# A change to a kernel

A Trainium2 kernel in raw Bass. Each change is traced through the code before it is run; then its result is given, and at the end why.

## The inputs

From the reference program:

~~~python
D_MODEL = 1024
BATCH = 1
SEQ = 1024
DEPTH = 1
CONV_WIDTH = 3
D_CONV = D_MODEL
CONV_GROUPS = 16
RET_HEADS = 4
RET_QK_DIM = D_MODEL // RET_HEADS
RET_V_DIM = 2 * D_MODEL // RET_HEADS
D_RET_QK = RET_HEADS * RET_QK_DIM
D_RET_V = RET_HEADS * RET_V_DIM
CHUNK = 128
ROPE_BASE = 10000.0
EPS = 1e-6
SPLITS = (D_CONV, D_CONV, D_CONV, D_CONV, D_RET_QK, D_RET_QK, D_RET_V, D_RET_V, D_MODEL, D_MODEL)
D_IN = sum(SPLITS)
kernel_name = "hybrid_shortconv_retention_gated_merge"
_drawn_inputs = setup_inputs
def setup_inputs(seed: int = 0) -> dict:
    key = jax.random.key(seed)
    ks = jax.random.split(key, 10)
    f32 = jnp.float32
    x = jax.random.normal(ks[0], (BATCH, SEQ, D_MODEL), f32)
    norm_g = 1.0 + 0.01 * jax.random.normal(ks[1], (DEPTH, D_MODEL), f32)
    w_in = jax.random.normal(ks[2], (DEPTH, D_MODEL, D_IN), f32) * D_MODEL ** -0.5
    conv_w = jax.random.normal(ks[3], (DEPTH, CONV_WIDTH, D_CONV), f32) * CONV_WIDTH ** -0.5
    conv_b = 0.01 * jax.random.normal(ks[4], (DEPTH, D_CONV), f32)
    w_a_out = jax.random.normal(ks[5], (DEPTH, D_CONV, D_MODEL), f32) * D_CONV ** -0.5
    w_b_out = jax.random.normal(ks[6], (DEPTH, D_RET_V, D_MODEL), f32) * D_RET_V ** -0.5
    w_o = jax.random.normal(ks[7], (DEPTH, D_MODEL, D_MODEL), f32) * D_MODEL ** -0.5
    final_g = 1.0 + 0.01 * jax.random.normal(ks[8], (D_MODEL,), f32)
    return {"x": x, "norm_g": norm_g, "w_in": w_in, "conv_w": conv_w, "conv_b": conv_b,
            "w_a_out": w_a_out, "w_b_out": w_b_out, "w_o": w_o, "final_g": final_g}
def setup_inputs(seed=0):
    import zlib
    import numpy as np
    out = dict(_drawn_inputs(seed))
    spreads = {}
    factors = {'norm_g': 6.154, 'conv_b': 200.0, 'final_g': 200.0, 'w_b_out': 8.0}
    for name, (base, spread) in spreads.items():
        noise = np.random.default_rng([zlib.crc32(name.encode()), seed]).standard_normal(out[name].shape)
        drawn = base * np.exp(spread * noise) if base else spread * noise
        out[name] = __import__('jax').numpy.asarray(drawn.astype(out[name].dtype))
    for name, factor in factors.items():
        out[name] = (out[name] * factor).astype(out[name].dtype)
    return out
~~~

## The kernel

This version passes the check below. Parts that the changes do not touch are left out, as marked.

~~~python
from contextlib import ExitStack
import numpy as np
import concourse.bass as bass
from concourse import mybir
F32 = mybir.dt.float32
F32R = mybir.dt.float32r
BF16 = mybir.dt.bfloat16
ACT = mybir.ActivationFunctionType
ALU = mybir.AluOpType
P = 128
D = 1024
T = 1024
KT = D // P
TT = T // P
BANK = 512
BANKS = 8
BLOCK = 1024
HEADS = 4
QK = D // HEADS
DQ = QK // P
V = 2 * D // HEADS
ET = V // P
CHUNK = P
EPS = 1e-6
HALF = T // 2
# ... lines 26 to 55 stand in the diff
    freq = (10000.0 ** (-(np.arange(0, QK, 2, dtype=np.float32) / np.float32(QK)).astype(np.float64)))
# ... lines 57 to 69 left out
    return rope, table.astype(np.float32), np.eye(P, dtype=np.float32)
# ... lines 71 to 77 stand in the diff
        return stack.enter_context(nc.sbuf_tensor(name, shape, dt))
    def sem(name):
        return held.enter_context(nc.semaphore(name))
    w_hi = sb(held, "w_hi", [P, RING, BLOCK], F32R)
    w_lo = sb(held, "w_lo", [P, RING, BLOCK], F32R)
    w_raw = sb(held, "w_raw", [P, RAW, BLOCK], F32)
    ident = sb(held, "ident", [P, P], F32)
# ... lines 85 to 88 left out
    rms_var, rms_scale, minus_half = (small[:, n * TT:(n + 1) * TT] for n in range(3))
    square_sum = small[:, 3 * TT:4 * TT]
    eps = small[:, 4 * TT:4 * TT + 1]
# ... lines 92 to 109 stand in the diff
            with ExitStack() as s2:
                u_pad = sb(s2, "u_pad", [P, T + CONV - 1], F32)
# ... lines 112 to 116 left out
        with ExitStack() as s:
# ... lines 118 to 123 left out
            state_hi = sb(s, "state_hi", [P, 2, DQ * V], F32R)
            state_lo = sb(s, "state_lo", [P, 2, DQ * V], F32R)
# ... lines 126 to 129 left out
            with ExitStack() as s2:
                rope_sb = sb(s2, "rope_sb", [P, 2, T], F32)
                turn_1 = sb(s2, "turn_1", [P, T], F32)
# ... lines 133 to 153 stand in the diff
        table[:, 0:P], table[:, P:P + 1], table[:, P + 1:P + 2], table[:, P + 2:P + 3], table[:, P + 3:P + 4])
    raw_in = [sem(f"raw_in{n}") for n in range(RAW)]
    hi_ready = sem("hi_ready")
    parts_ready = sem("parts_ready")
    block_done = sem("block_done")
# ... lines 159 to 178 stand in the diff
    mixed_out = sem("mixed_out")
    rope_in = sem("rope_in")
    turn_step = sem("turn_step")
# ... lines 182 to 188 stand in the diff
    state_ready = sem("state_ready")
    o_square_ready = sem("o_square_ready")
    o_var_ready = sem("o_var_ready")
# ... lines 192 to 197 stand in the diff
    merged_ready = sem("merged_ready")
# ... lines 199 to 202 left out
    last_square_ready = sem("last_square_ready")
# ... lines 204 to 209 stand in the diff
    def pair(j):
        return psum[:, 2 * j:2 * j + 2, :].rearrange("p b n -> p (b n)")
    block = held.enter_context(nc.Block())
    @block.sync
    def _(sp):
        def load_block(b, offset):
# ... lines 216 to 246 stand in the diff
        with sp.Fori(0, KT // 2) as i:
# ... lines 248 to 251 left out
                    sp.dma_start(mixed_a_d[2 * i + j // 2], mixed_a[:, j // 2, :]).then_inc(mixed_out, 16)
# ... lines 253 to 282 stand in the diff
            if half:
# ... lines 284 to 290 left out
            with sp.Fori(0, YB_BLOCKS // RING - 1) as i:
                for j in range(RING):
# ... lines 293 to 302 stand in the diff
                if first + YB_BLOCKS + k + RAW + 2 < STREAM:
                    load_block(0, first + YB_BLOCKS + k)
# ... lines 305 to 326 stand in the diff
            pool.wait_ge(o_square_ready, TT * h + (n + 1))
            nc.gpsimd.tensor_tensor(v, square_sum[:, n % 2:n % 2 + 1], eps, ALU.add)\
                .then_inc(o_var_ready, 1)
            pool.wait_ge(o_var_ready, 2 * TT * h + (2 * n + 1))
# ... lines 331 to 354 stand in the diff
            n = offset
# ... lines 356 to 387 stand in the diff
            act.wait_ge(conv_step, CONV_STEPS * c + 3)
            nc.scalar.activation(u_pad[:, CONV - 1:], pair(0), ACT.Copy).then_inc(pair_read[0], 1)
            split_hi(4 * c, CONV_0 + 3)
            split_hi(4 * c, CONV_0 + 4)
            act.wait_ge(block_done, 4 * c + (RING + CONV_0 + 3))
            act.wait_ge(conv_step, CONV_STEPS * c + 4)
            nc.scalar.activation(gate_zb[:, :], pair(2), ACT.Sigmoid).then_inc(sig_c_ready, 1)
# ... lines 395 to 421 left out
        with act.Fori(0, HEADS) as h:
            for j in range(4):
                split_hi(HEAD_BLOCKS * h, HEAD_0 + j + 2)
                if j % 2:
                    for d, part in enumerate((turn_1, turn_2)):
                        dst = (q_hi, k_hi)[j // 2]
                        act.wait_ge(turn_step, 2 * TURN_STEPS * h + (TURN_STEPS * (1 + j // 2) + (3, 5)[d]))
                        nc.scalar.activation(dst[:, d, :], part[:, :], ACT.Copy).then_inc(turn_hi_ready, 1)
            for s in range(4):
                split_hi(HEAD_BLOCKS * h, HEAD_0 + 4 + s + 2)
            for t in range(TT):
# ... lines 433 to 460 stand in the diff
            nc.scalar.activation(o_hi[:, e % RING, :], o_raw[:, e % RING, :], ACT.Copy).then_inc(o_hi_ready, 1)
        split_o_hi(0, 0)
        split_o_hi(0, 1)
        for half in range(2):
            first, e0 = LAST_0 + half * HALF_BLOCKS, half * YB_BLOCKS
# ... lines 466 to 474 left out
            for k in range(KT):
                act.wait_ge(merged_ready, half * KT + k + 1)
                if half and k == 0:
                    act.wait_ge(block_done, RING + LAST_0 + HALF_BLOCKS)
                nc.scalar.activation(m_hi[:, k, :], merged[:, k, :], ACT.Copy).then_inc(m_hi_ready, 1)
                if first + YB_BLOCKS + k + 2 < STREAM:
                    split_hi(0, first + YB_BLOCKS + k + 2)
                if half == 0 and k >= OUT_BLOCKS - 2:
                    split_o_hi(0, YB_BLOCKS + k - (OUT_BLOCKS - 2))
            for t in range(OUT_TILES):
                act.wait_ge(pair_read[t], last_read(t, half, 3))
                if half or t:
                    act.wait_ge(last_square_ready, half * OUT_TILES + t)
                nc.scalar.activation(unused_last[:, :], result[:, t, :], ACT.Square,
                                     accum_out=square_sum[:, t % 2:t % 2 + 1]).then_inc(last_square_ready, 1)
    @block.vector
    def _(dve):
        def split_lo(b, offset):
            n = offset
# ... lines 494 to 530 stand in the diff
# ... lines 531 to 535 left out
            dve.wait_ge(pair_read[0], c + (READ_CONV + 1))
            dve.wait_ge(block_done, 4 * c + (RING + CONV_0 + 2))
# ... lines 538 to 598 left out
        def score(h, n):
# ... lines 600 to 609 left out
            nc.vector.tensor_tensor(score_lo[:, n % 2, :], at[:, 0:P], score_hi[:, n % 2, :].bitcast(F32),
                                    ALU.subtract).then_inc(pair_read[0], 1)
        def new_state(h, n):
            for b in (2, 3):
                dve.wait_ge(bank_full[b], full_head(b, h, 1 + n))
            if n == 0:
                made = nc.vector.tensor_copy(state[:, :], pair(1))
            else:
# ... lines 618 to 631 stand in the diff
# ... lines 632 to 640 left out
# ... lines 641 to 666 stand in the diff
                split_lo(0, first + j + 2)
            dve.wait_ge(gates_back, 32 * (half + 1))
            n0 = half * KT
            def gated(k):
                if k < BANKS - 1:
                    dve.wait_ge(bank_full[k], full_last(k, half, 0))
# ... lines 673 to 691 left out
            for k in range(1, KT):
                add_mixed(k)
                if first + YB_BLOCKS + k + 1 < STREAM:
                    split_lo(0, first + YB_BLOCKS + k + 1)
# ... lines 696 to 701 stand in the diff
            dve.wait_ge(final_in, 16)
            def add_x(t):
                dve.wait_ge(bank_full[2 * t], full_last(2 * t, half, 1))
                if t < OUT_TILES - 1:
                    dve.wait_ge(bank_full[2 * t + 1], full_last(2 * t + 1, half, 1))
# ... lines 707 to 720 left out
    def _(pe):
        def product(dst, left, right, start, stop, l=slice(None), r=slice(None)):
            (l_hi, l_lo), (r_hi, r_lo) = left, right
# ... lines 724 to 736 stand in the diff
                    last = product(psum[:, 2 * j + part, :], (w_hi[:, slot, w], w_lo[:, slot, w]),
                                   (hi[:, k, t], lo[:, k, t]), k == 0, k == KT - 1)
            last.then_inc(block_done, 1)
        def row_blocks(b, n, read):
            for s in range(4):
                pe.wait_ge(parts_ready, b + (n + s + 1))
                slot = (n + s) % RING
                for kk in range(2):
                    k = 2 * s + kk
                    for t in range(TT):
                        if k == 0 and t % 2 == 0:
                            pe.wait_ge(pair_read[t // 2], read(t // 2))
                        rows, c = slice(t * P, (t + 1) * P), slice(kk * V, (kk + 1) * V)
                        last = product(psum[:, t, :], (h_hi[:, k, rows], h_lo[:, k, rows]),
                                       (w_hi[:, slot, c], w_lo[:, slot, c]), k == 0, k == KT - 1)
                        if k == KT - 1 and t < BANKS - 1:
# ... lines 753 to 781 stand in the diff
            return slice(n * P, (n + 1) * P)
        def scores(h, n):
            bank = n % 2
            pe.wait_ge(pair_read[0], head_read(0, h, 3 + max(n - 1, 0)))
            for d in range(DQ):
                last = product(psum[:, bank, 0:P], (k_hi[:, d, chunk(n)], k_lo[:, d, chunk(n)]),
# ... lines 788 to 801 left out
        def rows(h, n):
# ... lines 803 to 807 left out
            if n:
                pe.wait_ge(state_ready, (TT - 1) * h + n)
                for d in range(DQ):
                    c = slice(d * V, (d + 1) * V)
                    last = product(psum[:, bank, :], (q_hi[:, d, chunk(n)], q_lo[:, d, chunk(n)]),
                                   (state_hi[:, (n - 1) % 2, c], state_lo[:, (n - 1) % 2, c]), False, d == DQ - 1)
# ... lines 814 to 820 stand in the diff
            last.then_inc(bank_full[bank], 1)
        pe.wait_ge(ident_ready, 1)
        with pe.Fori(0, HEADS) as h:
            for j in range(4):
                channel_block(HEAD_BLOCKS * h, HEAD_0 + j, j, head_read(j, h, 0), h_hi, h_lo)
            row_blocks(HEAD_BLOCKS * h, HEAD_0 + 4, lambda j: head_read(j, h, 1))
# ... lines 827 to 832 stand in the diff
            for n in range(TT):
# ... lines 834 to 836 left out
                if n + 1 < TT - 1:
# ... lines 838 to 844 stand in the diff
            pe.wait_ge(o_ready, 4 * i + (half * YB_BLOCKS + e + 1))
# ... lines 846 to 855 left out
        for half in range(2):
# ... lines 857 to 880 left out
def weight_stream(w_in, w_a, w_b, w_o):
    def channels(w, c0):
        return w[:, c0:c0 + P].reshape(KT, P, P).transpose(1, 0, 2).reshape(P, BLOCK)
    def columns(w, c0):
        return [w[2 * s * P:(2 * s + 2) * P, c0:c0 + V].reshape(2, P, V).transpose(1, 0, 2).reshape(P, BLOCK)
                for s in range(4)]
# ... lines 887 to 894 stand in the diff
        blocks += [channels(w_in, ga0 + d * P), channels(w_a, d * P)]
# ... lines 896 to 901 stand in the diff
# ... lines 902 to 904 left out
    rope, table, identity = constants()
# ... lines 906 to 909 left out
        "columns": np.ascontiguousarray(np.concatenate([a.reshape(KT, P).T for a in per_tile], axis=1)),
# ... lines 911 to 923 left out
~~~

## The check

Each version is built for the chip and then run in the instruction-level simulator with its race detector on. The run must end, and the outputs must be finite and agree with the reference within bounds. A version can fail by a data race, a semaphore race, a deadlock, NaN or inf, wrong values, a read of memory that it has not written, or a refusal by the build. The simulator fills memory that was never written with NaN and refuses most reads of bytes that still belong to an earlier tile. The race detector takes semaphore waits and drains, with what follows from them, as order. Queue order serves between TensorE's matmuls and transposes, except in the row-tile case below; on another engine it does not order a compute instruction's write after an earlier compute instruction's read, whatever the distance. It also counts as data races, when nothing orders them, two engines on one PSUM bank and 32-partition quadrant, reads included; two matmuls from different row tiles of one tiling mode into one bank and quadrant; and two Pool instructions in which different Q7 cores both read or both write the same 16 partitions, the cores being counted from each operand's start partition. A wait on an engine's compute instruction covers its earlier compute instructions. Most reads of SBUF or PSUM bytes last written under another tensor's name are refused, padding included.

## Change 1, to the kernel above

~~~diff
--- before.py
+++ after.py
@@ -26,30 +26,34 @@
 CONV = 3
 RING = 4
 RAW = 2
-GB_BLOCKS, SILU_BLOCKS, CONV_BLOCKS, MIX_BLOCKS = KT, 4 * HEADS, 4 * KT, 2 * KT
-HEAD_BLOCKS, YB_BLOCKS, OUT_BLOCKS = 8, HEADS * ET, KT
-SILU_0 = GB_BLOCKS
-CONV_0 = SILU_0 + SILU_BLOCKS
+X_RING = 4
+GB_BLOCKS, CONV_BLOCKS, MIX_BLOCKS = KT, 4 * KT, 2 * KT
+HEAD_BLOCKS, YB_BLOCKS, OUT_BLOCKS = 8 + ET, HEADS * ET, KT
+SILU_0 = 8
+CONV_0 = GB_BLOCKS
 MIX_0 = CONV_0 + CONV_BLOCKS
 HEAD_0 = MIX_0 + MIX_BLOCKS
 LAST_0 = HEAD_0 + HEADS * HEAD_BLOCKS
 HALF_BLOCKS = YB_BLOCKS + OUT_BLOCKS
 STREAM = LAST_0 + 2 * HALF_BLOCKS
 READ_GB = 1
-READ_SILU = READ_GB + GB_BLOCKS // 4
-READ_CONV = READ_SILU + 2 * HEADS
+READ_CONV = READ_GB + GB_BLOCKS // 4
 READ_MIX = READ_CONV + KT
 READ_HEAD = READ_MIX + MIX_BLOCKS // 4
 RET_READS = [TT, TT - 1, TT, TT]
+HEAD_READS = [n + 4 for n in RET_READS]
+SILU_PAIR = [3, 0, 1, 2]
 def head_read(j, h, n):
-    return (3 + RET_READS[j]) * h + (READ_HEAD + n)
+    return HEAD_READS[j] * h + (READ_HEAD + n)
 def ret_read(j, h, n):
-    return head_read(j, h, 3 + n + 1)
+    return head_read(j, h, (4 if j == 3 else 3) + n + 1)
+def silu_reads(m):
+    return 4 if m == 0 else HEAD_READS[SILU_PAIR[m]]
 def last_read(j, half, n):
-    return READ_HEAD + HEADS * (3 + RET_READS[j]) + 3 * half + n
+    return READ_HEAD + HEADS * HEAD_READS[j] + 3 * half + n
 def full_head(bank, h, n):
     uses = [4, 4, TT - 1, TT - 1, 4, 4, 4, 4][bank]
-    return uses * h + n if bank == 7 else (1 + uses) * h + (HEADS + n + 1)
+    return uses * h + n if bank == 7 else (1 + uses) * h + (n + 1)
 def full_last(bank, half, n):
     return full_head(bank, HEADS, 0) + 2 * half + n
 def constants():
@@ -71,7 +75,7 @@
 def build(nc, x_t, x_rows, columns, weights, final_g, rope, head_table, identity, out):
     gate_b_d = nc.dram_tensor("gate_b_scratch", (KT, P, T), F32, kind="Internal").ap()
     mixed_a_d = nc.dram_tensor("mixed_a_scratch", (KT, P, T), F32, kind="Internal").ap()
-    silu_d = nc.dram_tensor("silu_scratch", (HEADS, TT, P, V), F32, kind="Internal").ap()
+    silu_d = nc.dram_tensor("silu_scratch", (HEADS * ET, P, T), F32, kind="Internal").ap()
     o_d = nc.dram_tensor("o_scratch", (2, HEADS * ET, P, HALF), F32, kind="Internal").ap()
     held = ExitStack()
     def sb(stack, name, shape, dt):
@@ -92,18 +96,19 @@
     psum = held.enter_context(nc.psum_tensor("psum", [P, BANKS, BANK], F32))
     def g_col(k):
         return cols[:, k:k + 1]
+    with ExitStack() as s:
+        rows_raw = sb(s, "rows_raw", [P, TT, D], F32)
+        diagonal = sb(s, "diagonal", [P, TT, P], F32)
+        ones = sb(s, "ones", [P, P], F32)
     with ExitStack() as upper:
         h_hi = sb(upper, "h_hi", [P, KT, T], F32R)
         h_lo = sb(upper, "h_lo", [P, KT, T], F32R)
         with ExitStack() as s:
-            x_raw = sb(s, "x_raw", [P, KT, T], F32)
-            squares = sb(s, "squares", [P, KT, T], F32)
-            ones = sb(s, "ones", [P, P], F32)
-            diagonal = sb(s, "diagonal", [P, TT, P], F32)
-        with ExitStack() as s:
+            xg_hi = sb(s, "xg_hi", [P, KT, T], F32R)
+            xg_lo = sb(s, "xg_lo", [P, KT, T], F32R)
+            x_raw = sb(s, "x_raw", [P, X_RING, T], F32)
             gate_b = sb(s, "gate_b", [P, 4, T], F32)
-            sig_z = sb(s, "sig_z", [P, TT, V], F32)
-            silu_z = sb(s, "silu_z", [P, TT, V], F32)
+            factors = sb(s, "factors", [P, T], F32)
         with ExitStack() as s:
             y_hi = sb(s, "y_hi", [P, KT, T], F32R)
             y_lo = sb(s, "y_lo", [P, KT, T], F32R)
@@ -133,21 +138,22 @@
                 turn_2 = sb(s2, "turn_2", [P, T], F32)
             with ExitStack() as s2:
                 state = sb(s2, "state", [P, DQ * V], F32)
-                silu_in = sb(s2, "silu_in", [P, 2, V], F32)
                 o_t = sb(s2, "o_t", [P, 2, ET, P], F32)
                 o_rows = sb(s2, "o_rows", [P, V], F32)
                 table = sb(s2, "table", [P, P + 4], F32)
                 unused = sb(s2, "unused", [P, V], BF16)
+                silu_z = sb(s2, "silu_z", [P, T], F32)
     with ExitStack() as last:
-        o_raw = sb(last, "o_raw", [P, RING, HALF], F32)
-        o_hi = sb(last, "o_hi", [P, RING, HALF], F32R)
-        o_lo = sb(last, "o_lo", [P, RING, HALF], F32R)
         m_hi = sb(last, "m_hi", [P, KT, HALF], F32R)
         m_lo = sb(last, "m_lo", [P, KT, HALF], F32R)
         merged = sb(last, "merged", [P, KT, HALF], F32)
+        result = sb(last, "result", [P, 4, D], F32)
+        o_raw = sb(last, "o_raw", [P, RING, HALF], F32)
+        silu_raw = sb(last, "silu_raw", [P, RING, HALF], F32)
+        o_hi = sb(last, "o_hi", [P, RING, HALF], F32R)
+        o_lo = sb(last, "o_lo", [P, RING, HALF], F32R)
         gate_b_in = sb(last, "gate_b_in", [P, KT, HALF], F32)
         mixed_in = sb(last, "mixed_in", [P, KT, HALF], F32)
-        result = sb(last, "result", [P, 4, D], F32)
         final_sb = sb(last, "final_sb", [P, D], F32)
         unused_last = sb(last, "unused_last", [P, D], BF16)
     decay, key_decay, xi_mean, xi, chunk_decay = (
@@ -159,20 +165,23 @@
     bank_full = [sem(f"bank_full{b}") for b in range(BANKS)]
     pair_read = [sem(f"pair_read{j}") for j in range(BANKS // 2)]
     consts_in = sem("consts_in")
-    x_in = [sem(f"x_in{k}") for k in range(KT)]
+    ident_in = sem("ident_in")
+    x_in = [sem(f"x_in{n}") for n in range(X_RING)]
+    rows_in = [sem(f"rows_in{t}") for t in range(TT)]
     pool_consts = sem("pool_consts")
     ident_ready = sem("ident_ready")
+    xg_hi_ready = sem("xg_hi_ready")
+    xg_ready = sem("xg_ready")
     squares_ready = sem("squares_ready")
-    sums_full = sem("sums_full")
+    var_ready = sem("var_ready")
     rms_ready = sem("rms_ready")
     diag_ready = sem("diag_ready")
-    rms_full = sem("rms_full")
+    factors_full = sem("factors_full")
     h_scaled = sem("h_scaled")
     h_hi_ready = sem("h_hi_ready")
-    h_ready = sem("h_ready")
+    h_ready = [sem(f"h_ready{n}") for n in range(2)]
+    gate_b_ready = sem("gate_b_ready")
     gate_b_out = sem("gate_b_out")
-    sig_z_ready = sem("sig_z_ready")
-    silu_out = sem("silu_out")
     sig_c_ready = sem("sig_c_ready")
     conv_step = sem("conv_step")
     y_ready = sem("y_ready")
@@ -182,7 +191,8 @@
     turn_hi_ready = sem("turn_hi_ready")
     v_hi_ready = sem("v_hi_ready")
     table_in = sem("table_in")
-    silu_back = [sem(f"silu_back{n}") for n in range(2)]
+    sig_z_ready = sem("sig_z_ready")
+    silu_out = sem("silu_out")
     score_made = sem("score_made")
     score_hi_ready = sem("score_hi_ready")
     state_hi_ready = sem("state_hi_ready")
@@ -192,6 +202,9 @@
     o_scale_ready = sem("o_scale_ready")
     o_out = [sem(f"o_out{n}") for n in range(2)]
     o_back = [sem(f"o_back{n}") for n in range(RING)]
+    first_back = sem("first_back")
+    silu_back = [sem(f"silu_back{n}") for n in range(RING)]
+    o_gated = sem("o_gated")
     o_hi_ready = sem("o_hi_ready")
     o_ready = sem("o_ready")
     gates_back = sem("gates_back")
@@ -204,6 +217,7 @@
     last_var_ready = sem("last_var_ready")
     last_scale_ready = sem("last_scale_ready")
     result_ready = sem("result_ready")
+    first_out = sem("first_out")
     result_out = sem("result_out")
     CONV_STEPS, TURN_STEPS = 5, 6
     OUT_TILES = HALF // P
@@ -216,31 +230,45 @@
             n = offset + RAW + 2
             sp.wait_ge(parts_ready, b + (n - RAW + 1))
             sp.dma_start(w_raw[:, n % RAW, :], weights[b + n]).then_inc(raw_in[n % RAW], 16)
-        sp.sem_inc(gate_b_out, 4 * 16)
-        sp.sem_inc(silu_out, TT * 16)
+        sp.sem_inc(silu_out, 16)
         sp.sem_inc(mixed_out, 2 * 16)
         for n in range(2):
             sp.sem_inc(o_out[n], 16)
-        sp.dma_start(x_raw[:, 0, :], x_t[0]).then_inc(x_in[0], 16)
-        sp.dma_start(ident[:, :], identity).then_inc(consts_in, 16)
+        def load_x(n):
+            sp.dma_start(x_raw[:, n % X_RING, :], x_t[n % KT]).then_inc(x_in[n % X_RING], 16)
+        def load_rows(t):
+            sp.dma_start(rows_raw[:, t, :], x_rows[t]).then_inc(rows_in[t], 16)
+        load_x(0)
         sp.dma_start(cols[:, :], columns).then_inc(consts_in, 16)
-        for k in range(1, KT):
-            sp.dma_start(x_raw[:, k, :], x_t[k]).then_inc(x_in[k], 16)
-        for n in range(RAW):
-            sp.dma_start(w_raw[:, n, :], weights[n]).then_inc(raw_in[n], 16)
-        for n in range(2):
-            load_block(0, n - 2)
-        with sp.Fori(0, GB_BLOCKS // 4) as i:
-            for j in range(4):
-                load_block(4 * i, j)
-                sp.wait_ge(pair_read[j], i + (READ_GB + 1))
-                sp.dma_start(gate_b_d[4 * i + j], gate_b[:, j, :]).then_inc(gate_b_out, 16)
-        with sp.Fori(0, HEADS) as g:
-            for s in range(4):
-                load_block(4 * g, SILU_0 + s)
-            for t in range(TT):
-                sp.wait_ge(pair_read[t // 2], 2 * g + (READ_SILU + t % 2 + 1))
-                sp.dma_start(silu_d[g, t], silu_z[:, t, :]).then_inc(silu_out, 16)
+        sp.dma_start(w_raw[:, 0, :], weights[0]).then_inc(raw_in[0], 16)
+        for k in range(1, X_RING):
+            load_x(k)
+        for k in range(X_RING, KT):
+            sp.wait_ge(xg_ready, k - X_RING + 1)
+            load_x(k)
+        sp.dma_start(w_raw[:, 1, :], weights[1]).then_inc(raw_in[1], 16)
+        sp.dma_start(ident[:, :], identity).then_inc(ident_in, 16)
+        for t in range(TT // 2):
+            load_rows(t)
+        load_block(0, -2)
+        for t in range(TT // 2, TT):
+            load_rows(t)
+        load_block(0, -1)
+        for k in range(X_RING):
+            sp.wait_ge(xg_ready, k + X_RING + 1)
+            load_x(KT + k)
+        load_block(0, 0)
+        for k in range(X_RING, KT):
+            sp.wait_ge(h_ready[k % 2], (k - X_RING) // 2 + 1)
+            load_x(KT + k)
+        for b in range(GB_BLOCKS):
+            if b:
+                load_block(0, b)
+            if b < 4:
+                sp.wait_ge(gate_b_ready, b + 1)
+            else:
+                sp.wait_ge(pair_read[b - 4], READ_GB + 2)
+            sp.dma_start(gate_b_d[b], gate_b[:, b % 4, :]).then_inc(gate_b_out, 16)
         with sp.Fori(0, KT) as c:
             for j in range(4):
                 load_block(4 * c, CONV_0 + j)
@@ -253,30 +281,41 @@
         with sp.Fori(0, HEADS) as h:
             for n in range(2):
                 sp.wait_ge(o_out[n], 64 * h + 16)
+            sp.wait_ge(silu_out, 64 * h + 16)
             sp.wait_ge(mixed_out, (2 + KT) * 16)
             sp.dma_start(rope_sb[:, :, :], rope.rearrange("c p t -> p c t")).then_inc(rope_in, 16)
-            for j in range(HEAD_BLOCKS):
+            def store_silu(m):
+                j = SILU_PAIR[m]
+                sp.wait_ge(pair_read[j], head_read(j, h, silu_reads(m)))
+                sp.dma_start(silu_d[ET * h + m], silu_z[:, :]).then_inc(silu_out, 16)
+            def store_o(n):
+                sp.wait_ge(pair_read[3], ret_read(3, h, n))
+                at = (n % 4) * P
+                sp.dma_start(o_d[n // 4].rearrange("(h e) p c -> h p e c", e=ET)[h, :, :, at:at + P],
+                             o_t[:, n % 2, :, :]).then_inc(o_out[n % 2], 16)
+            for j in range(SILU_0):
                 load_block(HEAD_BLOCKS * h, HEAD_0 + j)
                 if j == 5:
                     sp.wait_ge(turn_step, 2 * TURN_STEPS * h + 3 * TURN_STEPS)
                     sp.wait_ge(turn_hi_ready, 4 * h + 4)
                     sp.dma_start(table[:, :], head_table[h]).then_inc(table_in, 16)
-                    for n in range(2):
-                        sp.dma_start(silu_in[:, n, :], silu_d[h, n]).then_inc(silu_back[n], 16)
-            for n in range(TT):
-                if n + 2 < TT:
-                    sp.wait_ge(pair_read[2], ret_read(2, h, n))
-                    sp.dma_start(silu_in[:, n % 2, :], silu_d[h, n + 2]).then_inc(silu_back[n % 2], 16)
-                sp.wait_ge(pair_read[3], ret_read(3, h, n))
-                at = (n % 4) * P
-                sp.dma_start(o_d[n // 4].rearrange("(h e) p c -> h p e c", e=ET)[h, :, :, at:at + P],
-                             o_t[:, n % 2, :, :]).then_inc(o_out[n % 2], 16)
+            load_block(HEAD_BLOCKS * h, HEAD_0 + SILU_0)
+            store_silu(0)
+            for n in range(TT - 1):
+                store_o(n)
+            load_block(HEAD_BLOCKS * h, HEAD_0 + SILU_0 + 1)
+            store_silu(1)
+            store_o(TT - 1)
+            for m in range(2, ET):
+                load_block(HEAD_BLOCKS * h, HEAD_0 + SILU_0 + m)
+                store_silu(m)
         def load_o(half, e):
             sp.dma_start(o_raw[:, e % RING, :], o_d[half, e]).then_inc(o_back[e % RING], 16)
+            sp.dma_start(silu_raw[:, e % RING, :], silu_d[e, :, half * HALF:(half + 1) * HALF])\
+                .then_inc(silu_back[e % RING], 16)
         for n in range(2):
             sp.wait_ge(o_out[n], 64 * HEADS + 16)
-        for e in range(RING):
-            load_o(0, e)
+        sp.wait_ge(silu_out, 64 * HEADS + 16)
         for half in range(2):
             first = LAST_0 + half * HALF_BLOCKS
             at = half * HALF
@@ -293,10 +332,12 @@
                     load_block(4 * i, first + j)
                     sp.wait_ge(o_ready, 4 * i + (half * YB_BLOCKS + j + 1))
                     sp.dma_start(o_raw[:, j, :], o_d[half, 4 * i + (j + RING)]).then_inc(o_back[j], 16)
+                    sp.dma_start(silu_raw[:, j, :], silu_d[4 * i + (j + RING), :, at:at + HALF])\
+                        .then_inc(silu_back[j], 16)
             for j in range(RING):
                 load_block(0, first + YB_BLOCKS - RING + j)
             if half:
-                sp.wait_ge(result_out, 16 * OUT_TILES)
+                sp.wait_ge(first_out, 16 * OUT_TILES)
             sp.dma_start(result[:, :, :], x_rows[half * OUT_TILES:(half + 1) * OUT_TILES].rearrange("t p n -> p t n"))\
                 .then_inc(result_in, 16)
             for k in range(OUT_BLOCKS):
@@ -305,22 +346,22 @@
                 if half == 0 and k < RING:
                     sp.wait_ge(o_ready, YB_BLOCKS - RING + k + 1)
                     load_o(1, k)
-            for t in range(OUT_TILES):
-                sp.wait_ge(result_ready, half * OUT_TILES + t + 1)
-                sp.dma_start(out[half * OUT_TILES + t], result[:, t, :]).then_inc(result_out, 16)
-        sp.wait_ge(result_out, 2 * OUT_TILES * 16)
+        for t in range(OUT_TILES):
+            sp.wait_ge(result_ready, OUT_TILES + t + 1)
+            sp.dma_start(out[OUT_TILES + t], result[:, t, :]).then_inc(result_out, 16)
+        sp.wait_ge(result_out, OUT_TILES * 16)
     @block.gpsimd
     def _(pool):
         pool.memset(ones[:, :], 1.0).then_inc(pool_consts, 1)
         pool.memset(minus_half, -0.5).then_inc(pool_consts, 1)
         pool.memset(eps, EPS).then_inc(pool_consts, 1)
         pool.wait_ge(pool_consts, 3)
-        pool.wait_ge(pair_read[2], READ_GB)
+        pool.wait_ge(var_ready, 1)
         nc.gpsimd.tensor_tensor(rms_scale, rms_var, minus_half, ALU.pow).then_inc(rms_ready, 1)
-        for k in range(KT):
+        for k in range(1, KT, 2):
             pool.wait_ge(h_hi_ready, k + 1)
-            nc.gpsimd.tensor_tensor(h_lo[:, k, :], x_raw[:, k, :], h_hi[:, k, :].bitcast(F32), ALU.subtract)\
-                .then_inc(h_ready, 1)
+            nc.gpsimd.tensor_tensor(h_lo[:, k, :], x_raw[:, k % X_RING, :], h_hi[:, k, :].bitcast(F32), ALU.subtract)\
+                .then_inc(h_ready[1], 1)
         def o_factor(h, n):
             v = rms_var[:, n % 2:n % 2 + 1]
             r = rms_scale[:, n % 2:n % 2 + 1]
@@ -331,24 +372,29 @@
             nc.gpsimd.tensor_tensor(r, v, minus_half[:, 0:1], ALU.pow).then_inc(o_var_ready, 1)
             pool.wait_ge(o_var_ready, 2 * TT * h + (2 * n + 2))
             nc.gpsimd.tensor_tensor(r, r, xi, ALU.mult).then_inc(o_scale_ready, 1)
-        def state_low(h, n):
-            pool.wait_ge(state_hi_ready, (TT - 1) * h + (n + 1))
-            nc.gpsimd.tensor_tensor(state_lo[:, n % 2, :], state[:, :], state_hi[:, n % 2, :].bitcast(F32),
-                                    ALU.subtract).then_inc(state_ready, 1)
         with pool.Fori(0, HEADS) as h:
             pool.wait_ge(table_in, 16 * h + 16)
-            state_low(h, 0)
             for n in range(TT):
                 o_factor(h, n)
-                if n + 1 < TT - 1:
-                    state_low(h, n + 1)
+        pool.wait_ge(pair_read[3], ret_read(3, HEADS - 1, TT - 1))
+        for n in range(2):
+            pool.wait_ge(o_out[n], 64 + 16)
+        pool.wait_ge(silu_out, 64 + 16)
+        pool.dma_start(o_raw[:, :, :], o_d[0, 0:RING].rearrange("e p t -> p e t")).then_inc(first_back, 16)
+        pool.dma_start(silu_raw[:, :, :], silu_d[0:RING, :, 0:HALF].rearrange("e p t -> p e t")).then_inc(first_back, 16)
         for t in range(2 * OUT_TILES):
+            if t == OUT_TILES:
+                pool.wait_ge(result_ready, t)
+                pool.dma_start(out[t - 1], result[:, t - 1, :]).then_inc(first_out, 16)
             v, r = rms_var[:, t % 2:t % 2 + 1], rms_scale[:, t % 2:t % 2 + 1]
             pool.wait_ge(last_square_ready, t + 1)
             nc.gpsimd.tensor_scalar(v, square_sum[:, t % 2:t % 2 + 1], 1.0 / D, EPS, ALU.mult, ALU.add)\
                 .then_inc(last_var_ready, 1)
             pool.wait_ge(last_var_ready, t + 1)
             nc.gpsimd.tensor_tensor(r, v, minus_half[:, 0:1], ALU.pow).then_inc(last_scale_ready, 1)
+            if 1 <= t < OUT_TILES:
+                pool.wait_ge(result_ready, t)
+                pool.dma_start(out[t - 1], result[:, t - 1, :]).then_inc(first_out, 16)
     @block.scalar
     def _(act):
         def split_hi(b, offset):
@@ -356,32 +402,41 @@
             act.wait_ge(raw_in[n % RAW], 8 * b + 16 * (n // RAW + 1))
             act.wait_ge(block_done, b + (n + 1))
             nc.scalar.activation(w_hi[:, n % RING, :], w_raw[:, n % RAW, :], ACT.Copy).then_inc(hi_ready, 1)
+        act.wait_ge(consts_in, 16)
         for k in range(KT):
-            act.wait_ge(x_in[k], 16)
-            nc.scalar.activation(squares[:, k, :], x_raw[:, k, :], ACT.Square).then_inc(squares_ready, 1)
-        act.wait_ge(consts_in, 32)
+            act.wait_ge(x_in[k % X_RING], 16 * (k // X_RING + 1))
+            nc.scalar.activation(xg_hi[:, k, :], x_raw[:, k % X_RING, :], ACT.Copy, scale=g_col(k))\
+                .then_inc(xg_hi_ready, 1)
+            if k == 0:
+                split_hi(0, 0)
+        split_hi(0, 1)
+        act.wait_ge(ident_in, 16)
         nc.scalar.activation(ident_r[:, :], ident[:, :], ACT.Copy).then_inc(ident_ready, 1)
-        split_hi(0, 0)
-        split_hi(0, 1)
+        for t in range(TT):
+            act.wait_ge(rows_in[t], 16)
+            nc.scalar.activation(rows_raw[:, t, :], rows_raw[:, t, :], ACT.Square,
+                                 accum_out=square_sum[:, t:t + 1]).then_inc(squares_ready, 1)
+            if t == TT // 2:
+                split_hi(0, 2)
+        split_hi(0, 3)
+        def scaled_gate(j):
+            act.wait_ge(pair_read[j], READ_GB + 1)
+            nc.scalar.activation(gate_b[:, j, :], gate_b[:, j, :], ACT.Sigmoid).then_inc(gate_b_ready, 1)
         for k in range(KT):
+            if k == 2:
+                split_hi(0, 4)
+                scaled_gate(0)
             act.wait_ge(h_scaled, k + 1)
-            nc.scalar.activation(h_hi[:, k, :], x_raw[:, k, :], ACT.Copy).then_inc(h_hi_ready, 1)
-        act.wait_ge(h_ready, KT)
-        with act.Fori(0, GB_BLOCKS // 4) as i:
-            for j in range(4):
-                split_hi(4 * i, j + 2)
-                act.wait_ge(block_done, 4 * i + (RING + j + 1))
-                act.wait_ge(gate_b_out, 64 * i + 64)
-                nc.scalar.activation(gate_b[:, j, :], pair(j), ACT.Sigmoid).then_inc(pair_read[j], 1)
-        with act.Fori(0, HEADS) as g:
-            for s in range(4):
-                split_hi(4 * g, SILU_0 + s + 2)
-            for t in range(TT):
-                if t < BANKS - 1:
-                    act.wait_ge(bank_full[t], g + 1)
-                else:
-                    act.wait_ge(block_done, 4 * g + (RING + SILU_0 + 4))
-                nc.scalar.activation(sig_z[:, t, :], psum[:, t, :], ACT.Sigmoid).then_inc(sig_z_ready, 1)
+            nc.scalar.activation(h_hi[:, k, :], x_raw[:, k % X_RING, :], ACT.Copy).then_inc(h_hi_ready, 1)
+        split_hi(0, 5)
+        for j in range(1, 4):
+            scaled_gate(j)
+        for j in range(4):
+            split_hi(0, 4 + j + 2)
+            act.wait_ge(block_done, RING + 4 + j + 1)
+            act.wait_ge(gate_b_out, 64)
+            nc.scalar.activation(gate_b[:, j, :], pair(j), ACT.Sigmoid).then_inc(pair_read[j], 1)
+        act.wait_ge(gate_b_out, 16 * KT)
         with act.Fori(0, KT) as c:
             split_hi(4 * c, CONV_0 + 2)
             act.wait_ge(block_done, 4 * c + (RING + CONV_0 + 1))
@@ -433,28 +488,40 @@
                 if t < BANKS - 1:
                     act.wait_ge(bank_full[t], full_head(t, h, 0))
                 else:
-                    act.wait_ge(block_done, HEAD_BLOCKS * h + (RING + HEAD_0 + HEAD_BLOCKS))
+                    act.wait_ge(block_done, HEAD_BLOCKS * h + (RING + HEAD_0 + SILU_0))
                 nc.scalar.activation(v_hi[:, t, :], psum[:, t, :], ACT.Copy).then_inc(v_hi_ready, 1)
             score_parts(h, 0)
             score_parts(h, 1)
+            act.wait_ge(table_in, 16 * h + 16)
+            def silu_sigmoid(m):
+                split_hi(HEAD_BLOCKS * h, HEAD_0 + SILU_0 + m + 2)
+                act.wait_ge(block_done, HEAD_BLOCKS * h + (RING + HEAD_0 + SILU_0 + m + 1))
+                act.wait_ge(silu_out, 64 * h + (16 * m + 16))
+                nc.scalar.activation(silu_z[:, :], pair(SILU_PAIR[m]), ACT.Sigmoid).then_inc(sig_z_ready, 1)
+            silu_sigmoid(0)
             state_parts(h, 0)
-            act.wait_ge(table_in, 16 * h + 16)
             for n in range(TT):
                 if n + 2 < TT:
                     score_parts(h, n + 2)
+                o_bank = psum[:, 4 + n % 2, :]
                 act.wait_ge(bank_full[4 + n % 2], full_head(4, h, 1 + n // 2))
                 if n:
                     act.wait_ge(o_square_ready, TT * h + n)
-                nc.scalar.activation(unused[:, :], psum[:, 4 + n % 2, :], ACT.Square,
-                                     scale=xi_mean, accum_out=square_sum[:, n % 2:n % 2 + 1])\
-                    .then_inc(o_square_ready, 1)
+                nc.scalar.activation(unused[:, :], o_bank, ACT.Square, scale=xi_mean,
+                                     accum_out=square_sum[:, n % 2:n % 2 + 1]).then_inc(o_square_ready, 1)
                 if n + 1 < TT - 1:
                     state_parts(h, n + 1)
                 if n:
                     o_back_copy(h, n - 1)
+                act.wait_ge(o_scale_ready, TT * h + (n + 1))
+                nc.scalar.activation(o_rows[:, :], o_bank, ACT.Copy, scale=rms_scale[:, n % 2:n % 2 + 1])\
+                    .then_inc(pair_read[2], 1)
+            silu_sigmoid(1)
             o_back_copy(h, TT - 1)
+            for m in range(2, ET):
+                silu_sigmoid(m)
         def split_o_hi(i, e):
-            act.wait_ge(o_back[e % RING], 16 * i + 16 * (e // RING + 1))
+            act.wait_ge(o_gated, 4 * i + (e + 1))
             if e >= RING:
                 half, tile = divmod(e - RING, YB_BLOCKS)
                 act.wait_ge(block_done, 4 * i + (RING + LAST_0 + half * HALF_BLOCKS + tile + 1))
@@ -494,37 +561,53 @@
             dve.wait_ge(hi_ready, b + (n + 1))
             nc.vector.tensor_tensor(w_lo[:, n % RING, :], w_raw[:, n % RAW, :], w_hi[:, n % RING, :].bitcast(F32),
                                     ALU.subtract).then_inc(parts_ready, 1)
-        for j in (0, 1, 3):
+        for j in range(3):
             dve.sem_inc(pair_read[j], 1)
         dve.sem_inc(conv_step, CONV_STEPS)
         dve.sem_inc(turn_step, TURN_STEPS)
-        split_lo(0, 0)
+        dve.wait_ge(consts_in, 16)
+        for k in range(KT):
+            dve.wait_ge(xg_hi_ready, k + 1)
+            nc.vector.scalar_tensor_tensor(xg_lo[:, k, :], x_raw[:, k % X_RING, :], g_col(k),
+                                           xg_hi[:, k, :].bitcast(F32), ALU.mult, ALU.subtract)\
+                .then_inc(xg_ready, 1)
+            if k == 0:
+                split_lo(0, 0)
         split_lo(0, 1)
-        dve.wait_ge(sums_full, 1)
-        nc.vector.tensor_scalar(rms_var, psum[:, 5, 0:TT], 1.0 / D, EPS, ALU.mult, ALU.add)\
-            .then_inc(pair_read[2], 1)
+        split_lo(0, 2)
+        dve.wait_ge(squares_ready, TT)
+        nc.vector.tensor_scalar(rms_var, square_sum, 1.0 / D, EPS, ALU.mult, ALU.add).then_inc(var_ready, 1)
+        split_lo(0, 3)
         dve.wait_ge(rms_ready, 1)
-        dve.wait_ge(consts_in, 32)
+        dve.wait_ge(ident_in, 16)
         for t in range(TT):
             nc.vector.tensor_scalar(diagonal[:, t, :], ident[:, :], rms_scale[:, t:t + 1], None, ALU.mult)\
                 .then_inc(diag_ready, 1)
-        dve.wait_ge(rms_full, 2)
+        dve.wait_ge(factors_full, 2)
+        nc.vector.tensor_copy(factors[:, :], pair(3)).then_inc(pair_read[3], 1)
+        def scaled_gate(j):
+            dve.wait_ge(block_done, RING + j + 1)
+            nc.vector.tensor_tensor(gate_b[:, j, :], pair(j), factors[:, :], ALU.mult).then_inc(pair_read[j], 1)
+        def h_low(k):
+            dve.wait_ge(h_hi_ready, k + 1)
+            nc.vector.tensor_tensor(h_lo[:, k, :], x_raw[:, k % X_RING, :], h_hi[:, k, :].bitcast(F32), ALU.subtract)\
+                .then_inc(h_ready[0], 1)
+        dve.wait_ge(pair_read[3], READ_GB)
         for k in range(KT):
-            nc.vector.scalar_tensor_tensor(x_raw[:, k, :], x_raw[:, k, :], g_col(k), pair(3),
+            dve.wait_ge(x_in[k % X_RING], 32 + 16 * (k // X_RING + 1))
+            nc.vector.scalar_tensor_tensor(x_raw[:, k % X_RING, :], x_raw[:, k % X_RING, :], g_col(k), factors[:, :],
                                            ALU.mult, ALU.mult).then_inc(h_scaled, 1)
-        with dve.Fori(0, GB_BLOCKS // 4) as i:
-            for j in range(4):
-                split_lo(4 * i, j + 2)
-        with dve.Fori(0, HEADS) as g:
-            for s in range(4):
-                split_lo(4 * g, SILU_0 + s + 2)
-            dve.wait_ge(silu_out, TT * 16 * g + TT * 16)
-            for t in range(TT):
-                dve.wait_ge(sig_z_ready, TT * g + (t + 1))
-                nc.vector.tensor_tensor(silu_z[:, t, :], psum[:, t, :], sig_z[:, t, :], ALU.mult)\
-                    .then_inc(pair_read[t // 2], 1)
-        dve.wait_ge(gate_b_out, 64 + 16 * KT)
-        dve.wait_ge(silu_out, TT * 16 * (HEADS + 1))
+            if k == 1:
+                scaled_gate(0)
+                split_lo(0, 4)
+            if k % 2:
+                h_low(k - 1)
+        split_lo(0, 5)
+        for j in range(1, 4):
+            scaled_gate(j)
+        for j in range(4):
+            split_lo(0, 4 + j + 2)
+        dve.wait_ge(gate_b_out, 16 * KT)
         nc.vector.memset(u_pad[:, 0:CONV - 1], 0.0)
         with dve.Fori(0, KT) as c:
             def step(n):
@@ -618,14 +701,10 @@
                 dve.wait_ge(state_ready, (TT - 1) * h + n)
                 made = nc.vector.scalar_tensor_tensor(state[:, :], state[:, :], chunk_decay, pair(1), ALU.mult, ALU.add)
             made.then_inc(pair_read[1], 1)
-        def gated_rows(h, n):
-            dve.wait_ge(o_scale_ready, TT * h + (n + 1))
-            dve.wait_ge(silu_back[n % 2], 64 * h + 16 * (n // 2 + 1))
-            if n:
-                dve.wait_ge(bank_full[6 + (n - 1) % 2], full_head(6 + (n - 1) % 2, h, 1 + (n - 1) // 2))
-            nc.vector.scalar_tensor_tensor(o_rows[:, :], psum[:, 4 + n % 2, :], rms_scale[:, n % 2:n % 2 + 1],
-                                           silu_in[:, n % 2, :], ALU.mult, ALU.mult)\
-                .then_inc(pair_read[2], 1)
+        def state_low(h, n):
+            dve.wait_ge(state_hi_ready, (TT - 1) * h + (n + 1))
+            nc.vector.tensor_tensor(state_lo[:, n % 2, :], state[:, :], state_hi[:, n % 2, :].bitcast(F32),
+                                    ALU.subtract).then_inc(state_ready, 1)
         with dve.Fori(0, HEADS) as h:
             for j in range(4):
                 split_lo(HEAD_BLOCKS * h, HEAD_0 + j + 2)
@@ -641,26 +720,47 @@
             dve.wait_ge(table_in, 16 * h + 16)
             score(h, 0)
             score(h, 1)
+            def silu_product(m):
+                j = SILU_PAIR[m]
+                split_lo(HEAD_BLOCKS * h, HEAD_0 + SILU_0 + m + 2)
+                dve.wait_ge(sig_z_ready, ET * h + (m + 1))
+                nc.vector.tensor_tensor(silu_z[:, :], pair(j), silu_z[:, :], ALU.mult).then_inc(pair_read[j], 1)
+            silu_product(0)
             new_state(h, 0)
+            state_low(h, 0)
             for n in range(TT):
                 if n + 2 < TT:
                     score(h, n + 2)
                 if n + 1 < TT - 1:
                     new_state(h, n + 1)
-                gated_rows(h, n)
+                    state_low(h, n + 1)
+            for m in range(1, ET):
+                silu_product(m)
         def split_o_lo(i, e):
             dve.wait_ge(o_hi_ready, 4 * i + (e + 1))
             nc.vector.tensor_tensor(o_lo[:, e % RING, :], o_raw[:, e % RING, :], o_hi[:, e % RING, :].bitcast(F32),
                                     ALU.subtract).then_inc(o_ready, 1)
+        def gate_o(i, e):
+            n = e % RING
+            if e < RING:
+                dve.wait_ge(first_back, 32)
+            else:
+                dve.wait_ge(o_back[n], 16 * i + 16 * (e // RING))
+                dve.wait_ge(silu_back[n], 16 * i + 16 * (e // RING))
+            nc.vector.tensor_tensor(o_raw[:, n, :], o_raw[:, n, :], silu_raw[:, n, :], ALU.mult).then_inc(o_gated, 1)
+        gate_o(0, 0)
+        gate_o(0, 1)
         split_o_lo(0, 0)
         split_o_lo(0, 1)
         for half in range(2):
             first, e0 = LAST_0 + half * HALF_BLOCKS, half * YB_BLOCKS
             for j in range(2):
+                gate_o(0, e0 + j + 2)
                 split_lo(0, first + j + 2)
                 split_o_lo(0, e0 + j + 2)
             with dve.Fori(0, YB_BLOCKS // RING - 1) as i:
                 for j in range(2, 2 + RING):
+                    gate_o(i, e0 + j + 2)
                     split_lo(4 * i, first + j + 2)
                     split_o_lo(i, e0 + j + 2)
             for j in range(YB_BLOCKS - 2, YB_BLOCKS):
@@ -696,6 +796,8 @@
                 merged_lo(k)
             if half == 0:
                 split_lo(0, first + YB_BLOCKS + OUT_BLOCKS + 1)
+                gate_o(0, YB_BLOCKS)
+                gate_o(0, YB_BLOCKS + 1)
                 split_o_lo(0, YB_BLOCKS)
                 split_o_lo(0, YB_BLOCKS + 1)
             dve.wait_ge(result_in, 16 * (half + 1))
@@ -724,13 +826,13 @@
             nc.tensor.matmul(dst, l_hi, r_hi, start=start, stop=False)
             nc.tensor.matmul(dst, l_hi, r_lo, start=False, stop=False)
             return nc.tensor.matmul(dst, l_lo, r_hi, start=False, stop=stop)
-        def channel_block(b, n, j, read, hi, lo, arriving=False):
+        def channel_block(b, n, j, read, hi, lo, arrived=None):
             pe.wait_ge(parts_ready, b + (n + 1))
             pe.wait_ge(pair_read[j], read)
             slot = n % RING
             for k in range(KT):
-                if arriving:
-                    pe.wait_ge(h_ready, k + 1)
+                if arrived:
+                    pe.wait_ge(*arrived(k))
                 w = slice(k * P, (k + 1) * P)
                 for part in range(2):
                     t = slice(part * BANK, (part + 1) * BANK)
@@ -753,29 +855,25 @@
                             last.then_inc(bank_full[t], 1)
                 last.then_inc(block_done, 1)
         pe.sem_inc(block_done, RING)
-        pe.wait_ge(pool_consts, 2)
-        for k in range(KT):
-            pe.wait_ge(squares_ready, k + 1)
-            for t in range(TT):
-                last = nc.tensor.matmul(psum[:, 5, t:t + 1], squares[:, k, t * P:(t + 1) * P], ones[:, 0:1],
-                                        start=(k == 0 and t == 0), stop=(k == KT - 1), skip_group_check=True)
-        last.then_inc(sums_full, 1)
-        for part in range(2):
-            pe.wait_ge(diag_ready, (part + 1) * TT // 2)
-            nc.tensor.matmul(psum[:, 6 + part, :], ones[:, :],
-                             diagonal[:, part * TT // 2:(part + 1) * TT // 2, :].rearrange("p t n -> p (t n)"),
-                             start=True, stop=True).then_inc(rms_full, 1)
-        with pe.Fori(0, GB_BLOCKS // 4) as i:
-            for j in range(4):
-                channel_block(4 * i, j, j, i + READ_GB, h_hi, h_lo, arriving=j == 0)
-        with pe.Fori(0, HEADS) as g:
-            row_blocks(4 * g, SILU_0, lambda j: 2 * g + READ_SILU)
+        for j in range(4):
+            channel_block(0, j, j, READ_GB, xg_hi, xg_lo, (lambda k: (xg_ready, k + 1)) if j == 0 else None)
+            if j == 2:
+                pe.wait_ge(pool_consts, 3)
+                for part in range(2):
+                    pe.wait_ge(diag_ready, (part + 1) * TT // 2)
+                    nc.tensor.matmul(psum[:, 6 + part, :], ones[:, :],
+                                     diagonal[:, part * TT // 2:(part + 1) * TT // 2, :].rearrange("p t n -> p (t n)"),
+                                     start=True, stop=True).then_inc(factors_full, 1)
+        for j in range(4):
+            channel_block(0, 4 + j, j, READ_GB + 1, h_hi, h_lo,
+                          (lambda k: (h_ready[k % 2], k // 2 + 1)) if j == 0 else None)
         with pe.Fori(0, KT) as c:
             for j in range(4):
                 channel_block(4 * c, CONV_0 + j, j, c + READ_CONV, h_hi, h_lo)
-        pe.wait_ge(y_ready, KT)
         with pe.Fori(0, KT // 2) as i:
             for j in range(4):
+                if j == 1:
+                    pe.wait_ge(y_ready, KT)
                 hi, lo = (y_hi, y_lo) if j % 2 else (h_hi, h_lo)
                 channel_block(4 * i, MIX_0 + j, j, i + READ_MIX, hi, lo)
         def chunk(n):
@@ -814,7 +912,7 @@
             last.then_inc(bank_full[bank], 1)
         def transposed(h, n):
             bank = 6 + n % 2
-            pe.wait_ge(pair_read[3], head_read(3, h, 3 + max(n - 1, 0)))
+            pe.wait_ge(pair_read[3], head_read(3, h, 4 + max(n - 1, 0)))
             pe.wait_ge(pair_read[2], ret_read(2, h, n))
             for e in range(ET):
                 last = nc.tensor.transpose(psum[:, bank, e * P:(e + 1) * P], o_rows[:, e * P:(e + 1) * P], ident[:, :])
@@ -827,6 +925,10 @@
             pe.wait_ge(turn_step, 2 * TURN_STEPS * h + 3 * TURN_STEPS)
             scores(h, 0)
             scores(h, 1)
+            def silu_block(m):
+                j = SILU_PAIR[m]
+                channel_block(HEAD_BLOCKS * h, HEAD_0 + SILU_0 + m, j, head_read(j, h, silu_reads(m) - 1), h_hi, h_lo)
+            silu_block(0)
             for j in range(BANKS // 2):
                 pe.wait_ge(pair_read[j], head_read(j, h, 3))
             update(h, 0)
@@ -838,7 +940,10 @@
                     update(h, n + 1)
                 if n:
                     transposed(h, n - 1)
+            silu_block(1)
             transposed(h, TT - 1)
+            silu_block(2)
+            silu_block(3)
         def o_block(i, half, e, start, stop):
             n = LAST_0 + half * HALF_BLOCKS + e
             pe.wait_ge(parts_ready, 4 * i + (n + 1))
@@ -887,8 +992,6 @@
     b0, c0, x0, z0, q0, k0 = (n * D for n in range(6))
     v0, zb0, ga0, gb0 = 6 * D, 8 * D, 10 * D, 11 * D
     blocks = [channels(w_in, gb0 + d * P) for d in range(KT)]
-    for h in range(HEADS):
-        blocks += columns(w_in, zb0 + h * V)
     for c in range(KT):
         blocks += [channels(w_in, at + c * P) for at in (c0, x0, z0, b0)]
     for d in range(KT):
@@ -896,6 +999,7 @@
     for h in range(HEADS):
         blocks += [channels(w_in, at + h * QK + d * P) for at in (q0, k0) for d in range(DQ)]
         blocks += columns(w_in, v0 + h * V)
+        blocks += [channels(w_in, zb0 + h * V + e * P) for e in range(ET)]
     ends = [w_b[e * P:(e + 1) * P] for e in range(YB_BLOCKS)] + [w_o[k * P:(k + 1) * P] for k in range(OUT_BLOCKS)]
     return np.ascontiguousarray(np.stack(blocks + ends + ends))
 def kernel(x, norm_g, w_in, conv_w, conv_b, w_a_out, w_b_out, w_o, final_g):
~~~

### Trace

1. Hunks in order.
 - Constants: silu blocks leave the prologue and join each head (HEAD_BLOCKS 12, SILU_0 = 8 as an in-head offset). HEAD_READS = [12, 11, 12, 12], SILU_PAIR = [3,0,1,2]. `full_head` loses its HEADS term.
 - DRAM: `silu_d` becomes channel-major.
 - SBUF: new scope `rows_raw`, `diagonal`, `ones`; then `xg_hi/lo`, a four-slot `x_raw`, `factors`; `silu_z` moves beside the head state; `last` is reordered and gains `silu_raw`.
 - Semaphores: `x_in` ring, `rows_in`, `xg_*`, `h_ready[2]`, `gate_b_ready`, `first_back`, `silu_back`, `o_gated`, `first_out`.
 - SP: new prologue, head stores, `load_o` loads two tensors.
 - Pool: odd `h_lo`, first loads, first-half output stores.
 - ACT: xg_hi, row squares, gates, `silu_sigmoid`, o_rows scaling.
 - DVE: xg_lo, factors, gates, even `h_lo`, state_low, `silu_product`, `gate_o`.
 - PE: first four gate blocks on unnormalised xg, `silu_block`s.
 - Host: block order.

2. Stream order. The host emits 8 gate blocks, 32 conv, 16 mix, then per head 4+4+4 = 12, which matches HEAD_BLOCKS and CONV_0 = 8. Each `silu_block(m)` uses HEAD_0 + 8 + m, matching `channels(w_in, zb0 + h * V + e * P)`. Closed.

3. Weight parity. `split_hi` waits `raw_in[n % RAW]` at `8 * b + 16 * (n // RAW + 1)`. With b = 12h the slot parity stays the same and 12h/2 loads times 16 is 96h = 8b. Ring slot (12h) % 4 = 0. Closed. Calls in ACT's prologue: n = 0, 1, 2, 3, 4, 5, then 6..9, then conv from CONV_0+2 = 10. DVE: 0, 1, 2, 3, 4, 5, 6..9. SP raw: 0, 1 directly, `load_block(0,-2)` gives n = 2, -1 gives 3, 0 gives 4, b = 1..7 gives 5..11; conv j=0 gives 8+0+4 = 12. Closed.

4. Prologue pair counts. Initial `sem_inc(pair_read[j], 1)` for j = 0..2; pair 3 gets its one at `tensor_copy(factors, pair(3))`. The first four blocks wait READ_GB = 1. Pair 3 block (j=3) thus waits for factors. At j == 2 PE computes the broadcast into banks 6, 7; these are untouched earlier. Then `scaled_gate` on DVE makes 2 = READ_GB+1; second set waits 2; ACT's Sigmoid makes 3 = READ_CONV (1 + 8//4). Closed.

5. Does the prologue deadlock? PE block 2 needs split 2; ACT issues split 2 after t = 4 of the rows, waiting `block_done >= 3`, and the initial RING = 4 meets it. Raw slot 0 load for n = 2 waits `parts_ready >= 1`. SP order: rows 0..3, raw 2 (parts 1), rows 4..7, raw 3 (parts 2), second x loads. DVE does parts 0 after xg_lo 0, 1 and 2 after all xg. `load_x(KT+k)` waits xg_ready 5..8. Raw 4 waits parts_ready 3. Then `load_x(KT+4..7)` waits `h_ready[0] >= 1`, `h_ready[1] >= 1`, then 2, 2... with (k-4)//2+1: k=4,5 give 1; k=6,7 give 2.
 DVE: diagonals wait rms_ready, which follows var_ready. factors_full needs PE block 2 done: parts 3, available. `split_lo(0,3)` needs hi 4: ACT's split 3 needs raw 3, which SP issues after parts 2. Closed.
 Main DVE loop k = 0: x_in[0] >= 32+16 = 48, the third load. Each slot has loads n = s, s+4, s+8, s+12; k=4 waits 64, loaded after h_ready[0] >= 1. `h_low(0)` is issued at k = 1, after `scaled_gate(0)` (block_done 5, met by PE block 0) and `split_lo(0,4)`. Split 4 on ACT occurs at k == 2, before waiting h_scaled 3: `split_hi(0,4)` needs raw 4 and `block_done >= 5`, then `scaled_gate(0)` pair_read[0] >= 2. ACT has h_hi 0 and 1 already. DVE then h_low(0). Pool does k = 1 from `h_hi_ready >= 2`. SP's raw 4 precedes load 12. Closed; the k=4 load comes after both, with no cycle.
 `split_hi(0,5)` follows all h_hi; SP loads raw 5 at b = 1 after `gate_b_ready >= 1` and the store of gate 0; parts_ready >= 4. Fine. PE block 4 needs parts 5 only, and slot 0. PE block 3 precedes it: pair_read[3] 1, met.

6. Are x_raw slots overwritten safely? SP load 4 into slot 0 waits xg_ready 1, which follows DVE's read and, through xg_hi_ready, ACT's. Load 12 waits h_ready[0] >= 1, whose DVE subtraction follows h_hi. Load 13 waits h_ready[1], Pool's read. DVE's in-place scaling of slot 0 at k = 4 waits x_in. Two loads on one x_in semaphore: the next is issued only after the former is consumed. For n = 8 the wait is xg_ready 5, after load 4 was consumed. Closed.
 Does DVE's write of `x_raw` then ACT then h_low order? h_scaled and h_hi_ready. Closed.

7. Is memory reuse in the prologue clean? `rows_raw`, `diagonal`, `ones` share a stack start with `h_hi` and `h_lo`. Sizes per partition: rows_raw 32 KiB, diagonal 4 KiB, ones 0.5 KiB: 36.5 KiB. h_hi covers 0..32 KiB, h_lo 32..64. So h_hi overlays rows_raw, h_lo overlays diagonal and ones. First h_hi write needs h_scaled, after DVE saw factors_full 2, whose matmuls read diagonal and ones; squares were ACT's own, and DVE awaited squares_ready TT. ACT's h_hi after its own rows write: chained through h_scaled. Pool's h_lo[1] waits h_hi_ready. No rows DMA remains. Closed.
 y_hi overlays xg_hi. Where y's scope starts relative to `xg` matters: y is written in conv, after block_done 8 + ... and gate_b_out. `u_pad` is memset by DVE after `gate_b_out >= 128`. The u_pad bytes may overlie xg or x_raw. PE's xg reads finished before scaled gates 0..3 on DVE (block_done 5..8). Pool's last h_lo read of x_raw[7%4]: PE block 4 waits all h_ready, then ACT sigmoid, store, gate_b_out 128. Factors: DVE's reads end before gate_b_ready 4. Closed. ACT waits 128 too.

8. gate_b slots: DVE writes slot j, ACT sigmoids in place, SP stores; ACT's second write waits `gate_b_out >= 64`, with only four stores issued before (the next store waits pair_read READ_GB+2 = 3). Four DMAs all required, total exactly 64. Closed. The in-place sigmoid waits pair_read[j] >= 2 from DVE. Closed.

9. Rounding. Gate b for blocks 0..3 is (w·xg)·factor, equal to the normed product. F32R hi/lo with `g_col` scale. ACT's Copy with a pointer scale: hi = round(x·g); lo = x·g − hi. Closed. `square_sum` with eight columns sits at `small[:, 3*TT:4*TT]`, legal. In-place Square reads and writes rows_raw elementwise. Closed.

10. Mix: at i = 0, j = 0 uses h; `y_ready` moved to j == 1, the first y use. On later i, j = 0's h block is unaffected. Closed.

11. Head pair counts, base B = head_read(j,h,0). Three reads precede (channel, two row reads). Silu 0 uses pair 3: block waits head_read(3,h,3), product makes 4 = silu_reads(0). `transposed` starts at 4, ret_read(3) adds one: consistent. Before silu 0 in pair 3, PE's waits cover v_hi reads of banks 6, 7. Then pair 0 for m=1: waits HEAD_READS[0]−1 = 11 = 3 + TT scores. pair 1: 3+7 = 10. pair 2: 3+8 = 11. Closed.
 The loop `for j ...: pe.wait_ge(pair_read[j], head_read(j,h,3))` still holds for pair 3. Bank order: silu 1 is in banks 0, 1 while ACT reads bank 5 for o and DVE nothing there; pair_read[0] counts score reads. Scores' first part is scaled by DVE (mult) and the count comes from the subtraction `nc.vector.tensor_tensor(score_lo..., at[:, 0:P], ...)`. Closed.

12. Head full counts. bank 0: row_blocks 1 + 4 scores = 5 per head; full_head = 5h + n + 1. Silu uses no bank_full. Bank 7 has 4 per head and the row block's last has none. Channel blocks use only block_done. Closed. Banks in silu stage formerly gave HEADS more, removed. Closed.

13. silu_z slot. ACT's sigmoid m waits `silu_out >= 64h + 16m + 16`: initial 16 plus stores. DVE's product waits sig_z_ready 4h+m+1, SP stores after pair_read. Single slot, one DMA in flight. For h+1 the wait is 64(h+1)+16, all stored. But `silu_z` shares s2 with rope/turn of the next head: SP waits silu_out before rope load; turn writes come after rope_in presumably. Closed: rope is awaited for any turn arithmetic.
 First write of silu_z in head h overlays turn bytes: 4 KiB + offset. ACT now waits `table_in` before, which SP issues after turn_step 3·TURN_STEPS and turn_hi_ready 4h+4. Closed.

14. Deadlock in head body. ACT `silu_sigmoid(0)` needs split 10 (HEAD_0+8+2), raw 10 loaded at in-head j = 6 (offset 6+4 = 10), which waits parts of n = 8+... `parts_ready >= b+n−1`, i.e. split 8; DVE has done s = 0..3, splits 6..9. Closed. `silu_sigmoid(1)` splits 11, raw loaded at j = 7. split 12: SP `load_block(SILU_0)` waits parts 11, i.e. split_lo 10, done in silu_product(0). Then store 0, store_o 0..6. split 13 load at SILU_0+1 waits parts 12, i.e. split_lo 11, in DVE `silu_product(1)` after the loop; ACT split 11 is before `o_back_copy(7)`. DVE reaches that after its loop, whose last `state_low(h, 6)` needs ACT `state_parts(h, 6)`, issued at n = 5. PE order is `transposed(6)`, silu 1, `transposed(7)`; silu 1 needs only part 9 and DVE's scores, and `transposed(7)` needs ACT's o_rows 7, issued before `silu_sigmoid(1)`. That sigmoid needs silu_out 64h+32, store 0, issued before any store_o. Splits 13, 14, 15 follow products 1, 2, 3 in turn. No cycle.

15. o_rows moved to ACT. ACT writes chunk n after `o_back_copy(h, n-1)`, which comes after the transpose of n−1 (its body is left out, but its PSUM source is that transpose). Rms slot n%2 is rewritten by Pool only after `o_square_ready` n+3, behind ACT's scale read. ACT's square n+2 reuses square_sum after waiting o_scale_ready for n. Closed.

16. `state_low` on DVE. state_lo slot (n+1)%2 was read by PE in rows(n). ACT waits bank_full for rows(n) at square n, before `state_parts(h, n + 1)`, and DVE waits state_hi_ready n+2. `new_state` waits state_ready n before overwriting `state`. Closed.

17. Final overlays. m_hi, m_lo, merged and result take 0..64 KiB, the place of h_hi/h_lo, still read by silu blocks 2 and 3; SP waits silu_out 64·4+16, and DVE and ACT passed product 3. o_raw and silu_raw begin at 64 KiB, the first 16 KiB of the head scope, whose names are left out; Pool loads there after `ret_read(3, HEADS-1, 7)`, so after every `rows` and `update`, as transposed(7) is queued behind them and the Trainium skill states that matmuls complete in program order. Only silu blocks remain on PE, reading h and w. silu_z, which those blocks' results still use, is allocated near the end of the head scope, well past 80 KiB. Source data is head 0, covered by o_out 80 and silu_out 80. Closed on the printed names.

18. gate_o counts. e = 0..3 wait first_back 32; e = 4 waits o_back[0] 16, its first SP load; e = 16 waits 64 = three loop loads plus load_o(1,0). o_gated 4i + e + 1. SP reload waits o_ready, later on DVE than the silu_raw read. Closed.

19. Output stores. Pool stores out[0..2] after scales 1..3 and out[3] at t = 4; first_out reaches 64, and SP waits 64 before refilling `result`. Pool waits result_ready 4 before last_square 5, so no cycle. SP stores four, waits 64. Closed.

20. Space, prologue peak: 64 + 64 + 16 + 16 + 4 KiB = 167936 bytes; weight rings 40960; ident and ident_r about 1024; cols and small a few hundred. About 210200 of about 212,800 (the skill's about 208 KiB usable). Fits, unless an unseen held tensor is large; the unprinted lines 85 to 88 hold the small ones.

21. Forecast: no fault found. The riskiest access is Pool's early write of `o_raw` over head memory, closed by `pool.wait_ge(pair_read[3], ret_read(3, HEADS - 1, TT - 1))`. The residual doubt is the space margin and the unseen head layout. A pass is expected.

Verdict before the run: it passes the check (chance of passing: 77 in 100).

### Result

The version deadlocked.

~~~text
DeadlockException: Deadlock detected!
simulate(): machine quiescent with 46 timeline(s) still parked — deadlock:
  core 0 I-1551: parked on SemWait { wait: SyncWait { sync_type: semaphore, id: 175, ant_name: Some("o_gated"), wait_mode: sem_ge_imm, wait_value: Some(17), wait_reg: None }, receive_overhead_ns: 4 }
  core 0 I-2366: parked on SemWait { wait: SyncWait { sync_type: semaphore, id: 180, ant_name: Some("m_hi_ready"), wait_mode: sem_ge_imm, wait_value: Some(8), wait_reg: None }, receive_overhead_ns: 7 }
  core 0 I-4927: parked on SemWait { wait: SyncWait { sync_type: semaphore, id: 181, ant_name: Some("m_ready"), wait_mode: sem_ge_imm, wait_value: Some(8), wait_reg: None }, receive_overhead_ns: 29 }
[cut]
~~~

## Why change 1 failed

Another version passed the same check. Against the failing version:

~~~diff
--- before.py
+++ after.py
@@ -546,8 +546,9 @@
                 nc.scalar.activation(m_hi[:, k, :], merged[:, k, :], ACT.Copy).then_inc(m_hi_ready, 1)
                 if first + YB_BLOCKS + k + 2 < STREAM:
                     split_hi(0, first + YB_BLOCKS + k + 2)
-                if half == 0 and k >= OUT_BLOCKS - 2:
-                    split_o_hi(0, YB_BLOCKS + k - (OUT_BLOCKS - 2))
+            if half == 0:
+                split_o_hi(0, YB_BLOCKS)
+                split_o_hi(0, YB_BLOCKS + 1)
             for t in range(OUT_TILES):
                 act.wait_ge(pair_read[t], last_read(t, half, 3))
                 if half or t:
~~~

In half 0, ACT runs the loop over `KT = 8`. At k = 6 it raises `m_hi_ready` to 7, then `if half == 0 and k >= OUT_BLOCKS - 2:` calls `split_o_hi(0, YB_BLOCKS + k - (OUT_BLOCKS - 2))`, that is e = 16. The change made this wait `act.wait_ge(o_gated, 4 * i + (e + 1))`: 17.

Increment 17 comes only from DVE's `gate_o(0, YB_BLOCKS)`, placed after the `merged_lo(k)` calls. The last of those needs `m_hi_ready` 8, which ACT raises at k = 7, behind its parked wait. The message shows both waits, `o_gated` 17 and `m_hi_ready` 8. A third, `m_ready` 8, is likely PE, held up behind `merged_lo`. The message does not name the engines.

In the passing kernel the wait was on `o_back`, met by a DMA that SP issues after `o_ready` 13 and after a `load_block` that needs DVE only up to its `split_lo` at k = 1, not the last `merged_lo`.

The repair calls `split_o_hi(0, YB_BLOCKS)` and the next one after the loop, so `m_hi_ready` 8 precedes the wait. That cures the cycle. The rule is from the code: each engine's waits block its later instructions. A chip would hang too; the Trainium skill's hang guide lists unsatisfiable semaphore waits as a cause.

The trace in hindsight. Step 18 went wrong. "`gate_o` counts ... o_gated 4i + e + 1. ... Closed." It checked that the values agree but never where `gate_o(0, YB_BLOCKS)` stands in DVE's queue relative to ACT's `split_o_hi`. No step walked the queues of ACT and DVE through half 0's merge loop. The printed lines sufficed: the diff shows `gate_o(0, YB_BLOCKS)` below `merged_lo(k)`, and ACT's loop shows the first `split_o_hi` at k = 6, between increments 7 and 8 of `m_hi_ready`. The body of `merged_lo` is not printed, but `m_hi_ready` can serve only the low part of `merged`, and the last call needs eight of them.

Steps 5 and 14 searched for cycles in the prologue and the head, and step 19 in the output stores; the stage where the semaphore of ACT's wait was exchanged got only a count. The recount of e = 16 needing `o_back` 64 is right: three loop loads plus `load_o(1, 0)`.

To carry over. When a wait moves from a DMA's semaphore to another engine's, find the instruction that makes each needed increment and list what that engine must pass first, at every call site of the helper, including those inside another loop.
